# A change to a kernel

A Trainium2 kernel in Tile. Each change is traced through the code before it is run; then its result is given, and at the end why.

## The inputs

From the reference program:

~~~python
D_MODEL = 1024
BATCH = 1
SEQ = 512
DEPTH = 2
CHUNK = 64
HGRN_BLOCK = 16
SB_BLOCK = 128
N_EVEN = (DEPTH + 1) // 2
N_ODD = DEPTH // 2
A_HEADS = 4
A_DK = 128
A_DV = 128
A_QK = A_HEADS * A_DK
A_V = A_HEADS * A_DV
B_HEADS = 4
B_HD = 128
B_WIDTH = B_HEADS * B_HD
P_EVEN = 2 * A_QK + 2 * A_V + 3 * B_WIDTH
MIX_EVEN = A_V + B_WIDTH
C_HEADS = 8
C_DQK = 64
C_DV = 128
C_QK = C_HEADS * C_DQK
C_V = C_HEADS * C_DV
C_CONV = 4
P_ODD = 2 * C_QK + 2 * C_V + 2 * C_HEADS
FFN_DIM = 2816
FFN_CONV = 3
EPS = 1e-6
kernel_name = 'hybrid_hgrn2_stickbreak_mlstm_convglu'
_drawn_inputs = setup_inputs
def setup_inputs(seed: int = 0) -> dict:
    key = jax.random.key(seed)
    ks = jax.random.split(key, 24)
    def nrm(k, shape, scale):
        return jax.random.normal(k, shape, jnp.float32) * scale
    d = D_MODEL
    gate_b = jnp.concatenate([
        nrm(ks[13], (N_ODD, C_HEADS), 0.1),
        jnp.linspace(3.0, 6.0, C_HEADS, dtype=jnp.float32)[None, :] + nrm(ks[14], (N_ODD, C_HEADS), 0.1)], axis=-1)
    return {
        'x': nrm(ks[0], (BATCH, SEQ, d), 1.0),
        'c': nrm(ks[1], (BATCH, d), 1.0),
        'ada_w': nrm(ks[2], (DEPTH, d, 6 * d), 0.5 * d ** -0.5),
        'ada_b': nrm(ks[3], (DEPTH, 6 * d), 0.02),
        'norm_mix_g': 1.0 + nrm(ks[4], (DEPTH, d), 0.02),
        'norm_ffn_g': 1.0 + nrm(ks[5], (DEPTH, d), 0.02),
        'even_w_in': nrm(ks[6], (N_EVEN, d, P_EVEN), d ** -0.5),
        'even_w_out': nrm(ks[7], (N_EVEN, MIX_EVEN, d), MIX_EVEN ** -0.5),
        'hgrn_lb': nrm(ks[8], (N_EVEN, A_QK), 0.5),
        'hgrn_norm_g': 1.0 + nrm(ks[9], (N_EVEN, A_V), 0.02),
        'odd_w_in': nrm(ks[10], (N_ODD, d, P_ODD), d ** -0.5),
        'odd_conv_w': nrm(ks[11], (N_ODD, C_CONV, 2 * C_QK), C_CONV ** -0.5),
        'odd_conv_b': nrm(ks[12], (N_ODD, 2 * C_QK), 0.02),
        'odd_gate_b': gate_b,
        'odd_norm_g': 1.0 + nrm(ks[15], (N_ODD, C_V), 0.02),
        'odd_w_out': nrm(ks[16], (N_ODD, C_V, d), C_V ** -0.5),
        'ffn_w_in': nrm(ks[17], (DEPTH, d, 2 * FFN_DIM), d ** -0.5),
        'ffn_conv_w': nrm(ks[18], (DEPTH, FFN_CONV, FFN_DIM), FFN_CONV ** -0.5),
        'ffn_conv_b': nrm(ks[19], (DEPTH, FFN_DIM), 0.02),
        'ffn_w_out': nrm(ks[20], (DEPTH, FFN_DIM, d), FFN_DIM ** -0.5),
        'final_g': 1.0 + nrm(ks[21], (d,), 0.02),
    }
def setup_inputs(seed=0):
    import zlib
    import numpy as np
    out = dict(_drawn_inputs(seed))
    spreads = {}
    factors = {'norm_mix_g': 6.407,
     'norm_ffn_g': 6.259,
     'hgrn_norm_g': 8.0,
     'odd_conv_b': 64.0,
     'odd_norm_g': 200.0,
     'ffn_conv_b': 8.0,
     'final_g': 20.989}
    for name, (base, spread) in spreads.items():
        noise = np.random.default_rng([zlib.crc32(name.encode()), seed]).standard_normal(out[name].shape)
        drawn = base * np.exp(spread * noise) if base else spread * noise
        out[name] = jnp.asarray(drawn.astype(out[name].dtype))
    for name, factor in factors.items():
        out[name] = (out[name] * factor).astype(out[name].dtype)
    return out
~~~

## The kernel

This version passes the check below. Parts that the changes do not touch are left out, as marked.

~~~python
from contextlib import ExitStack, nullcontext
import concourse.bass as bass
import concourse.tile as tile
from concourse import mybir
from concourse.masks import make_identity
from concourse._compat import with_exitstack
F32 = mybir.dt.float32
F32R = mybir.dt.float32r
U8 = mybir.dt.uint8
AF = mybir.ActivationFunctionType
ALU = mybir.AluOpType
P = 128
D = 1024
T = 512
KD = D // P
NCH = T // P
F = 2816
NF = F // P
# ... lines 19 to 27 left out
                  ("fconv_w", 132), ("fconv_b", 44), ("gate_b", 1)):
    PAR[_name] = _n
    _n += _w
NPAR = _n
@with_exitstack
# ... lines 33 to 44 stand in the diff
    uid = [0]
    def nm(s):
        uid[0] += 1
        return f"{s}_{uid[0]}"
    def wt(name, shape=None, dt=F32):
        t = work.tile([P, 520], dt, tag="w", name=nm(name))
        if shape is None:
            return t[:, 0:T]
        n = 1
        for d in shape[1:]:
            n *= d
        t = t[:shape[0], 0:n]
        return t if len(shape) == 2 else t.rearrange("p (a b) -> p a b", a=shape[1])
    def ps_acc():
        return acc.tile([P, T], F32, tag="acc", name=nm("acc"))
    def ps_mx():
        return mxp.tile([P, T], F32, tag="mx", name=nm("mx"))
    def drain(gen, hooks=None):
        for i, _ in enumerate(gen):
            if hooks and i in hooks:
                hooks[i]()
# ... lines 66 to 95 left out
    def ada_chunk(layer, cb):
        a = wt("adaacc")
        before = ada_open[:]
        del ada_open[:]
        for k2 in range(4):
            r = adap.tile([P, 2, T], F32, tag="ada", name=nm("adaraw"))
            nc.sync.dma_start(r, ada_w[layer, k2 * 256:(k2 + 1) * 256, cb * 512:(cb + 1) * 512]
                              .rearrange("(k p) c -> p k c", p=P))
            for i2 in range(2):
# ... lines 105 to 107 left out
                else:
                    nc.vector.scalar_tensor_tensor(a, r[:, i2, :], cs[:, k:k + 1], a, op0=ALU.mult, op1=ALU.add)
            if k2 == 3 and before:
                ada_open.extend(before)
                ada_close()
            yield 0
        ada_open.append((layer, cb, a))
    ada_open = []
    def ada_close():
        while ada_open:
            layer, cb, a = ada_open.pop(0)
            ps = ps_mx()
            for j in range(4):
                nc.tensor.transpose(ps[:, j * P:(j + 1) * P], a[:, j * P:(j + 1) * P], ident)
            o = layer * 48 + cb * 4
            nc.vector.tensor_reduce(mod[:, o:o + 4], ps.rearrange("p (j r) -> p j r", j=4), mybir.AxisListType.X,
                                    ALU.add)
            nc.vector.tensor_add(mod[:, o:o + 4], mod[:, o:o + 4], pc("ada_b", o, 4))
    def ada_many(layer, chunks):
        for cb in chunks:
            yield from ada_chunk(layer, cb)
    def modc(layer, part, j):
        o = layer * 48 + part * 8 + j
        return mod[:, o:o + 1]
    def make_affine(layer, which, j0=0, n=KD):
        g = pc("mix_g" if which == 0 else "ffn_g", layer * 8 + j0, n)
# ... lines 134 to 153 stand in the diff
        nc.vector.tensor_copy(hi, src)
        nc.vector.tensor_sub(lo, src, hi.bitcast(F32))
        return hi, lo
    def mm3(out, ah, al, bh, bl, start, stop):
        nc.tensor.matmul(out, ah, bh, start=start, stop=False)
# ... lines 159 to 165 stand in the diff
                ts = slice(hf * 256, hf * 256 + 256)
# ... lines 167 to 174 stand in the diff
            return
        for s in range(tiles):
# ... lines 177 to 197 stand in the diff
        def __init__(self, t0, n, split=False):
            self.t0, self.n, self.count, self.split = t0, n, 0, split
            self.sl = slice(t0, t0 + n)
        def add(self, j):
            s = small.tile([P, 256], F32, tag="sq", name=nm("sq"))[:, :self.n]
            nc.scalar.activation(s, x[j][:, self.sl], AF.Square)
            self.count += 1
            if self.count == 1:
                self.acc = small.tile([P, 256], F32, tag="sqa", name=nm("sqa"), bufs=2)[:, :self.n]
                self.first = s
            elif self.count == 2:
                nc.gpsimd.tensor_add(self.acc, self.first, s)
            elif self.count < KD or not self.split:
# ... lines 211 to 215 left out
        def rstd(self):
            return rstd_of(self.ps, self.n // P)
    def ssq_of(parts, nt):
        ps = ps_mx()
        with behind():
            for t in range(nt):
                for i, s in enumerate(parts):
# ... lines 223 to 225 left out
    def rstd_of(ps, nt):
        v = small.tile([P, NCH], F32, tag="nv", name=nm("nv"))[:, :nt]
        nc.scalar.activation(v, ps[:, 0:nt], AF.Identity, bias=eps_t, scale=1.0 / D)
        r = small.tile([P, NCH], F32, tag="nr", name=nm("nr"))[:, :nt]
        nc.gpsimd.tensor_tensor(r, v, mhalf[:, :nt], op=ALU.pow)
        rb = ps_mx()
        with behind():
            for t in range(nt):
                nc.tensor.transpose(rb[:, t * P:(t + 1) * P], r[:, t:t + 1].to_broadcast([P, P]), ident)
        return rb[:, :nt * P]
    class Handoff:
        last = False
# ... lines 238 to 243 stand in the diff
                make_affine(self.layer, self.which)
# ... lines 245 to 265 stand in the diff
    def halves_out(w, row0, kn, acts, layer, which, hand, i0, i1, ksplit=None):
        cols = 512 if kn <= 4 else 256
        nb = cols // P
        n = D // cols
        held = {}
        hooks = hand.hooks(0, i0, i1)
        for hf in range(2):
            st = hand.st[hf] = Stat(hf * 256, 256, hand.last and hf == 1)
            done = 0
# ... lines 275 to 281 stand in the diff
                    ranges = [range(ksplit), range(ksplit, kn)]
                for ks_ in ranges:
                    for s in range(nb):
                        if pss[s] is None:
                            pss[s] = ps_acc()[:, :256]
# ... lines 287 to 294 stand in the diff
                        j = cb * nb + s
                        x_update(ps, layer, which, j, st.sl)
                        st.add(j)
                        if hf == 1 and done in hooks:
                            hooks[done]()
# ... lines 300 to 311 stand in the diff
        ssq = small.tile([P, NCH], F32, tag="hs", name=nm("hs"))
        for t in range(NCH):
            junk = small.tile([P, P], F32, tag="junk", name=nm("junk"), bufs=2)
            if scales is None:
                nc.scalar.activation(junk, ops_list[t], AF.Square, accum_out=ssq[:, t:t + 1])
            else:
                nc.scalar.activation(junk, ops_list[t], AF.Square, scale=scales[:, t:t + 1], accum_out=ssq[:, t:t + 1])
        r = small.tile([P, NCH], F32, tag="hr", name=nm("hr"))
        nc.gpsimd.tensor_scalar(r, ssq, P * EPS, None, op0=ALU.add)
        nc.gpsimd.tensor_tensor(r, r, mhalf, op=ALU.pow)
        return r
    def weave(chains, cover, width=2):
# ... lines 324 to 326 left out
        while active or pending:
            while len(active) < width and pending and pending[0][0]():
                active.append(pending.pop(0)[1]())
# ... lines 330 to 335 left out
            while n > 0 and not done:
# ... lines 337 to 342 left out
    def hgrn_head(hd, q, Q, f, k, va, sgs, out):
        ST = wt("ST", [P, NCH, P])
        dps = ps_mx()
        for c in range(NCH):
            s = slice(c * P, (c + 1) * P)
# ... lines 348 to 351 left out
        pb = f
        for l in range(LEVELS):
            m = 1 << l
            nb = P // (2 * m)
            lps = ps_mx()
            for c in range(NCH):
                s = slice(c * P, (c + 1) * P)
                qu = Q[:, s].rearrange("p (b two m) -> p b two m", two=2, m=m)[:, :, 1, :]
                nc.tensor.matmul(lps[:, c * 64:(c + 1) * 64].rearrange("p (b m) -> p b m", m=m), k[:, s], qu,
                                 start=True, stop=True)
            pv = pb[:, 0:T // m].rearrange("p (b two) -> p b two", two=2)
            nbt = nb * NCH
            Qv = Q.rearrange("p (b two m) -> p b two m", two=2, m=m)
            Kv = k.rearrange("p (b two m) -> p b two m", two=2, m=m)
            nc.vector.tensor_mul(Qv[:, :, 1, :], Qv[:, :, 1, :], pv[:, :, 0:1].to_broadcast([P, nbt, m]))
            nc.gpsimd.tensor_mul(Kv[:, :, 0, :], Kv[:, :, 0, :], pv[:, :, 1:2].to_broadcast([P, nbt, m]))
            pn = small.tile([P, 256], F32, tag="pb", name=nm("pb"))
            nc.gpsimd.tensor_mul(pn[:, 0:nbt], pv[:, :, 0], pv[:, :, 1])
            pb = pn
            nc.vector.copy_predicated(
                ST.rearrange("p c (b two m) -> p (c b) two m", two=2, m=m)[:, :, 1, :],
                masks[:, l, :].rearrange("p (b m) -> p b m", m=m),
                lps[:, 0:256].rearrange("p (b m) -> p b m", m=m))
            yield HG_STEP
        off = wt("off", [P, 2, P])
        offb = wt("offb", [P, 2, 256])
        p7 = ps_mx()
# ... lines 379 to 381 left out
        for i in range(2):
            nc.vector.tensor_scalar_mul(Q[:, (2 * i + 1) * P:(2 * i + 2) * P], Q[:, (2 * i + 1) * P:(2 * i + 2) * P],
                                        pb[:, 2 * i:2 * i + 1])
            nc.vector.tensor_scalar_mul(k[:, 2 * i * P:(2 * i + 1) * P], k[:, 2 * i * P:(2 * i + 1) * P],
                                        pb[:, 2 * i + 1:2 * i + 2])
        nc.scalar.copy(off, p7[:, 0:256].rearrange("p (a t) -> p a t", a=2))
        yield HG_STEP
        p8 = ps_mx()
# ... lines 390 to 392 left out
        nc.scalar.copy(offb, p8.rearrange("p (a t) -> p a t", a=2))
        yield HG_STEP
        ops = ps_mx()
        hs = slice(hd * P, (hd + 1) * P)
# ... lines 397 to 407 left out
        on = wt("on", [P, NCH, P])
# ... lines 409 to 420 left out
    def sb_head(hd, q, k, vb, out):
        sc = float(P) ** -0.5
        AT = [wt("AT") for _ in range(NCH)]
        for qb in range(NCH):
# ... lines 425 to 445 left out
            for kb in range(qb + 1):
                nc.scalar.copy(AT[kb][:, qb * P:(qb + 1) * P], tps[:, kb * P:(kb + 1) * P])
            yield SB_STEP // 2
        ops = ps_mx()
        hs = slice(hd * P, (hd + 1) * P)
        with behind():
            for kb in range(NCH):
                nc.tensor.matmul(ops[:, kb * P:], vb[kb][:, hs], AT[kb][:, kb * P:], start=(kb == 0), stop=(kb == NCH - 1),
                                 skip_group_check=True)
        hi = wt("obh", dt=F32R)
        lo = wt("obl", dt=F32R)
        nc.scalar.copy(hi, ops)
        nc.vector.tensor_sub(lo, ops, hi.bitcast(F32))
        out[4 + hd] = (hi, lo)
        yield 1
    def even_layer():
        w = even_w_in[0]
        h = [None] * KD
        va, vb = [None] * NCH, [None] * NCH
        qs, ks, ff, kk, qa, Qa = ([None] * 4 for _ in range(6))
        o = [None] * 8
        last_keep = [None]
        def keep(dst, i0, name):
            def sink(s, ps):
                dst[i0 + s] = wt(name)
                nc.scalar.copy(dst[i0 + s], ps)
                last_keep[0] = nc.cur_bb.bb.instructions[-1]
# ... lines 473 to 480 stand in the diff
            for k2 in range(4):
                r = adap.tile([P, 2, 2, 256], F32, tag="ada", name=nm("adaraw"))
                for part, c0 in ((0, D), (1, 0)):
                    nc.sync.dma_start(r[:, :, part, :], ada_w[0, k2 * 256:(k2 + 1) * 256, c0 + q * 256:c0 + (q + 1) * 256]
                                      .rearrange("(k p) c -> p k c", p=P))
                for i2 in range(2):
# ... lines 487 to 489 left out
                    elif k == 0:
                        nc.scalar.activation(a, r[:, 0], AF.Copy, scale=cs[:, 0:1])
                    else:
                        nc.vector.scalar_tensor_tensor(a, r[:, i2], cs[:, k:k + 1], a, op0=ALU.mult, op1=ALU.add)
        def conditioned(q):
            a = aq[q]
            ps = ps_mx()
            for j in range(4):
                nc.tensor.matmul(ps[:, j:j + 1], a[:, j // 2, (j % 2) * P:(j % 2 + 1) * P], ones1, start=True, stop=True)
            nc.vector.tensor_add(mod[:, 8 + 2 * q:10 + 2 * q], ps[:, 0:2], pc("ada_b", 8 + 2 * q, 2))
            nc.vector.tensor_add(mod[:, 2 * q:2 * q + 2], ps[:, 2:4], pc("ada_b", 2 * q, 2))
# ... lines 501 to 518 stand in the diff
            nc.scalar.activation(sq, x[j], AF.Square)
            if xx is None:
                xx = sq
            else:
                nc.vector.tensor_add(xx, xx, sq)
        conditioning(0)
        rb = rstd_of(ssq_of((xx,), NCH), NCH)
        vps = [ps_acc() for _ in range(NCH)]
        kps = [ps_mx() for _ in range(2)]
# ... lines 528 to 541 left out
        for t in range(NCH):
            keep(vb, 0, "vb")(t, vps[t])
        for t in range(2):
            keep(ks, 0, "kb")(t, kps[t])
# ... lines 546 to 586 left out
        nc.vector.tensor_scalar(oml, lb, -1.0, 1.0, op0=ALU.mult, op1=ALU.add)
        def cover():
            yield from fm_piece(w, 2048, h, keep(qs, 0, "qb"))
            yield from fm_piece(w, 2816, h, keep(ks, 2, "kb"))
            yield from fm_piece(w, 2304, h, keep(qs, 2, "qb"))
            yield from tm_block(w, 1024, h, keep(va, 0, "va"))
            yield from fm_piece(w, 512, h, f_sink(0))
            yield from fm_piece(w, 0, h, q_sink(0))
            yield from ada_many(0, (4,))
            yield from fm_piece(w, 1536, h, g_sink(0))
            yield from ada_many(0, (5,))
            yield from fm_piece(w, 768, h, f_sink(2))
            yield from ada_many(0, (6,))
            yield from fm_piece(w, 256, h, q_sink(2))
            yield from ada_many(0, (7,))
            yield from fm_piece(w, 1792, h, g_sink(2))
            yield from ada_many(0, (8, 9))
            yield from partial_out(even_w_out[0], 512, 4, o[4:], 0, 0)
        cov = cover()
        chains = [(lambda i=i: qs[i] is not None and ks[i] is not None,
                   lambda i=i: sb_head(i, qs[i], ks[i], vb, o)) for i in range(NHB)]
        chains += [(lambda i=i: qa[i] is not None,
                    lambda i=i: hgrn_head(i, qa[i], Qa[i], ff[i], kk[i], va, sgs, o)) for i in range(NHA)]
        weave(chains, cov)
        drain(cov)
        ada_close()
        return o
# ... lines 614 to 630 stand in the diff
        fg = wt("fg", [H, T])
        o = PAR["gate_b"]
        e = wt("e", [H, T])
        for gt, p0 in ((fg, 32), (ig, 0)):
            nc.scalar.activation(gt, gps[p0:p0 + H, :], AF.Identity, bias=par[p0:p0 + H, o:o + 1])
            nc.scalar.copy(e, gps[64 + p0:64 + p0 + H, :])
# ... lines 637 to 640 left out
        nc.vector.scalar_tensor_tensor(fg, fg, 0.0, e, op0=ALU.min, op1=ALU.subtract)
        b = wt("b", [H, T])
        rmask = wt("rmask", [H, T])
        nc.gpsimd.memset(rmask, 1.0)
        nc.gpsimd.memset(rmask[:, 0:T:P], 0.0)
        nc.vector.tensor_tensor_scan(b, rmask, fg, 0.0, op0=ALU.mult, op1=ALU.add)
        A = [wt("A", [H, T]) for _ in range(NCH)]
        base = wt("base", [H, T])
        nc.vector.tensor_sub(base, ig, b)
        M = wt("M", [H, T])
        prev = 0.0
        for ct in range(NCH):
            cs_ = slice(ct * P, (ct + 1) * P)
            nc.vector.tensor_tensor_scan(M[:, cs_], base[:, cs_], base[:, cs_], prev, op0=ALU.max, op1=ALU.max)
            end = b[:, (ct + 1) * P - 1:(ct + 1) * P]
            if ct + 1 < NCH:
# ... lines 657 to 659 left out
                src = base if ct == 0 else A[ct]
# ... lines 661 to 666 left out
    def gate_cols(rows):
# ... lines 668 to 678 left out
        with behind():
            for ct in range(NCH):
                for kb in range(ct + 1):
                    src = base if kb == ct else A[ct]
# ... lines 683 to 689 left out
        cols = const.tile([P, 144], F32, name="gcols")
# ... lines 691 to 694 left out
    def mlstm_head(hd, qk, va, gates, finish, before=None, pause=0):
# ... lines 696 to 699 left out
        cols, aidx, mo, eo = gates
# ... lines 701 to 714 left out
        for kb in range(NCH):
# ... lines 716 to 718 left out
            bs = slice(kb * P, (kb + 1) * P)
# ... lines 720 to 769 left out
    def odd_layer(hand):
# ... lines 771 to 782 left out
        def conv_sink(i0):
            def sink(s, ps):
# ... lines 785 to 787 left out
                for tap in range(3):
                    sh = 3 - tap
# ... lines 790 to 793 left out
        def silu(j):
# ... lines 795 to 797 left out
            src = cvs[j]
            parts = []
            low = wt("kl", dt=F32R) if j >= 4 else None
            for i in range(2):
                own, oth = slice(i * 64, i * 64 + 64), slice(64 - i * 64, 128 - i * 64)
                st = wt("stk", dt=F32R)
# ... lines 804 to 818 left out
        def finish(j, yT):
            if sig[j] is None and ogs[j] is not None:
                open_gates(range(j - j % 2, j - j % 2 + 2))
            if sig[j] is None:
                ys[j] = wt("yT")
                nc.scalar.copy(ys[j], yT)
                return
            nc.vector.scalar_tensor_tensor(sig[j], yT, gains[:, 4 + j:5 + j], sig[j], op0=ALU.mult, op1=ALU.mult)
            o[j] = split_act(sig[j], "oc")
        def open_gates(js):
            for j in js:
                if sig[j] is not None:
# ... lines 831 to 833 left out
            for j in js:
                if ys[j] is not None and o[j] is None:
                    finish(j, ys[j])
        drain(tm_block(w, 1024, h, v_sink(0)), hand.hooks(1, 8, 12))
        rows = odd_gates(h)
        drain(fm_piece(w, 0, h, conv_sink(0)))
        gates = []
        drain(fm_piece(w, 512, h, conv_sink(4)), {6: lambda: gates.extend(gate_cols(rows))})
        def silus(*js):
            for j in js:
                silu(j)
        silus(0, 4)
# ... lines 846 to 857 stand in the diff
        def ready(i):
            need = [cvs[i // 2], cvs[4 + i // 2], va[3][i // 4]]
            if i == 3:
                need += [cvs[2], cvs[6]]
            elif i > 3:
                need += cvs + ogs[:4] + [ys[3] if o[3] is None else o[3]]
            return all(n is not None for n in need)
        chains = [(lambda i=i: ready(i),
                   lambda i=i: mlstm_head(i, qk, va, gates, finish, befores.get(i), 4 if i < 2 else 0)) for i in range(NHC)]
        weave(chains, cov)
# ... lines 868 to 878 stand in the diff
                    ada_close()
        def act_a(fi, aps):
            c0t = wt("cv")
            o = layer * 66
            nc.scalar.activation(c0t, aps, AF.Identity, bias=pc("fconv_b", layer * 22 + fi),
                                 scale=pc("fconv_w", o + 44 + fi))
            nc.vector.scalar_tensor_tensor(c0t[:, 1:], aps[:, :T - 1], pc("fconv_w", o + 22 + fi),
                                           c0t[:, 1:], op0=ALU.mult, op1=ALU.add)
            nc.vector.scalar_tensor_tensor(c0t[:, 2:], aps[:, :T - 2], pc("fconv_w", o + fi),
                                           c0t[:, 2:], op0=ALU.mult, op1=ALU.add)
            return c0t
# ... lines 890 to 899 stand in the diff
                for s in range(2):
# ... lines 901 to 951 stand in the diff
    hand = Handoff(1, 1)
    drain(halves_out(odd_w_out[0], 512, 4, o[4:], 1, 0, hand, 1, 3, ksplit=3))
    class Final(Handoff):
        last = True
        def ssq(self, hf):
            self.st[hf].ssq()
        def mod(self, hf):
            st = self.st[hf]
            rb = st.rstd()
            for j0, j1 in ((0, 1), (1, 3), (3, 5), (5, 7), (7, 8)):
                t1 = wt("fin", [P, j1 - j0, st.n])
                for j in range(j0, j1):
                    nc.vector.scalar_tensor_tensor(t1[:, j - j0, :], x[j][:, st.sl], pc("final_g", j), rb,
                                                   op0=ALU.mult, op1=ALU.mult)
                nc.sync.dma_start(outT[j0 * P:j1 * P, st.sl].rearrange("(a p) t -> p a t", p=P), t1)
    fin = Final(0, 0)
    ffn(1, hand, ada_many(1, (10, 11)), fin)
    fin.ssq(1)
    fin.mod(1)
def kernel(**inputs):
# ... lines 972 to 974 left out
    from concourse import mybir as _mybir
    from concourse.bass_utils import run_bass_kernel_spmd as _run
    a = {k: _np.asarray(v) for k, v in inputs.items()}
    def cols(v):
# ... lines 979 to 1001 left out
    args = [nc.dram_tensor(k, v.shape, _mybir.dt.from_np(v.dtype), kind="ExternalInput").ap() for k, v in arrays.items()]
    args.append(nc.dram_tensor("outT", (D, T), _mybir.dt.float32, kind="ExternalOutput").ap())
# ... lines 1004 to 1007 left out
~~~

## The check

Each version is built for the chip and then run in the instruction-level simulator with its race detector on. The run must end, and the outputs must be finite and agree with the reference within bounds. A version can fail by a data race, a semaphore race, a deadlock, NaN or inf, wrong values, a read of memory that it has not written, or a refusal by the build. The simulator fills memory that was never written with NaN and refuses most reads of bytes that still belong to an earlier tile. Tile gives a tile its slot at its first write; tiles of one tag take their slots in the order in which the code first writes them, while other ready work may be reordered; a deadlock over slots is found when the kernel is built.

## Change 1, to the kernel above

~~~diff
--- before.py
+++ after.py
@@ -33,12 +33,11 @@
 def trunk(ctx: ExitStack, tc: tile.TileContext, xT, par_d, masks_d, ada_w, even_w_in, even_w_out,
           odd_w_in, odd_w_out, ffn_w_in, ffn_w_out, outT):
     nc = tc.nc
-    NW, NR, NS, NA = 45, 2, 3, 3
+    NW, NR, NA = 72, 4, 2
     const = ctx.enter_context(tc.tile_pool(name="const", bufs=1))
     work = ctx.enter_context(tc.tile_pool(name="work", bufs=NW))
     rawp = ctx.enter_context(tc.tile_pool(name="rawp", bufs=NR))
     adap = ctx.enter_context(tc.tile_pool(name="adap", bufs=NA))
-    wsp = ctx.enter_context(tc.tile_pool(name="wsp", bufs=NS))
     small = ctx.enter_context(tc.tile_pool(name="small", bufs=4))
     acc = ctx.enter_context(tc.tile_pool(name="acc", bufs=4, space=bass.MemoryType.PSUM))
     mxp = ctx.enter_context(tc.tile_pool(name="mxp", bufs=4, space=bass.MemoryType.PSUM))
@@ -134,20 +133,46 @@
         o = layer * 48 + (1 if which == 0 else 4) * 8 + j0
         i = layer * 2 + which
         nc.vector.scalar_tensor_tensor(affA[:, i, j0:j0 + n], mod[:, o:o + n], 1.0, g, op0=ALU.add, op1=ALU.mult)
-    def load_split(srcs, kn, cols, name="w", pool_lo=False):
-        n = kn * cols
-        raw = rawp.tile([P, 2048], F32, tag="raw", name=nm(name + "raw"))[:, :n]
-        hi = wsp.tile([P, 2048], F32R, tag="wh", name=nm(name + "h"))[:, :n]
-        lo = wsp.tile([P, 2048], F32R, tag="wl", name=nm(name + "l"))[:, :n]
+    class Weights:
+        def __init__(self, ku, cw, pieces):
+            self.ku, self.cw, self.pieces = ku, cw, pieces
+        def get(self, k, cl):
+            hi, lo = self.pieces[k // self.ku]
+            o = k % self.ku * self.cw
+            cl = slice(o + cl.start, o + cl.stop)
+            return hi[:, cl], lo[:, cl]
+    def load_raw(srcs, kn, cols, name):
+        raw = rawp.tile([P, 1024], F32, tag="raw", name=nm(name + "raw"))[:, :kn * cols]
         r3 = raw.rearrange("p (k c) -> p k c", k=kn)
         o = 0
         for src in srcs:
             wd = src.shape[1]
             nc.sync.dma_start(r3[:, :, o:o + wd], src.rearrange("(k p) c -> p k c", p=P))
             o += wd
-        nc.scalar.copy(hi, raw)
-        (nc.gpsimd if pool_lo else nc.vector).tensor_sub(lo, raw, hi.bitcast(F32))
-        return hi.rearrange("p (k c) -> p k c", k=kn), lo.rearrange("p (k c) -> p k c", k=kn)
+        return raw
+    def split_w(src, name, view=None, pool_lo=False):
+        hi = wt(name + "h", dt=F32R)[:, :512]
+        lo = wt(name + "l", dt=F32R)[:, :512]
+        n = 1
+        for d in src.shape[1:]:
+            n *= d
+        h, l = hi[:, :n], lo[:, :n]
+        if len(src.shape) == 3:
+            h, l = (t.rearrange("p (k c) -> p k c", k=src.shape[1]) for t in (h, l))
+        nc.scalar.copy(h, src)
+        (nc.gpsimd if pool_lo else nc.vector).tensor_sub(l, src, h.bitcast(F32))
+        return hi, lo
+    def load_split(srcs, kn, cols, name="w", pool_lo=False):
+        kr = 1024 // cols
+        ku = min(512 // cols, kn)
+        pieces = []
+        for k0 in range(0, kn, kr):
+            k1 = min(k0 + kr, kn)
+            raw = load_raw([src[k0 * P:k1 * P, :] for src in srcs], k1 - k0, cols, name)
+            for u in range(0, k1 - k0, ku):
+                n = min(ku, k1 - k0 - u)
+                pieces.append(split_w(raw[:, u * cols:(u + n) * cols], name, pool_lo=pool_lo))
+        return Weights(ku, cols, pieces)
     def split_act(src, name):
         hi = wt(name + "h", dt=F32R)
         lo = wt(name + "l", dt=F32R)
@@ -159,7 +184,7 @@
         nc.tensor.matmul(out, ah, bl, start=False, stop=False)
         nc.tensor.matmul(out, al, bh, start=False, stop=stop)
     def fm_piece(w, c0, h, sink, tiles=2, halves=False):
-        wh, wl = load_split([w[:, c0:c0 + tiles * P]], KD, tiles * P)
+        wp = load_split([w[:, c0:c0 + tiles * P]], KD, tiles * P)
         pss = [ps_acc() for _ in range(tiles)] if halves else None
         if halves:
             for hf in range(2):
@@ -167,8 +192,7 @@
                 for s in range(tiles):
                     sl = slice(s * P, (s + 1) * P)
                     for k in range(KD):
-                        mm3(pss[s][:, ts], wh[:, k, sl], wl[:, k, sl], h[k][0][:, ts], h[k][1][:, ts],
-                            k == 0, k == KD - 1)
+                        mm3(pss[s][:, ts], *wp.get(k, sl), h[k][0][:, ts], h[k][1][:, ts], k == 0, k == KD - 1)
                         yield 1
             for s in range(tiles):
                 sink(s, pss[s])
@@ -177,21 +201,20 @@
             ps = ps_acc()
             sl = slice(s * P, (s + 1) * P)
             for k in range(KD):
-                mm3(ps, wh[:, k, sl], wl[:, k, sl], h[k][0], h[k][1], k == 0, k == KD - 1)
+                mm3(ps, *wp.get(k, sl), h[k][0], h[k][1], k == 0, k == KD - 1)
                 yield 1
             sink(s, ps)
     def tm_block(w, c0, h, sink):
-        a = load_split([w[0:512, c0:c0 + 512]], 4, 512)
-        b = load_split([w[512:1024, c0:c0 + 512]], 4, 512)
+        wp = load_split([w[:, c0:c0 + 512]], KD, 512)
         for t in range(NCH):
             ps = ps_acc()
             ts = slice(t * P, (t + 1) * P)
             for k in range(KD):
-                wh, wl = a if k < 4 else b
+                wh, wl = wp.get(k, slice(0, 512))
                 ah, al = h[k]
-                nc.tensor.matmul(ps, ah[:, ts], wh[:, k % 4, :], start=(k == 0), stop=False)
-                nc.tensor.matmul(ps, ah[:, ts], wl[:, k % 4, :], start=False, stop=False)
-                nc.tensor.matmul(ps, al[:, ts], wh[:, k % 4, :], start=False, stop=(k == KD - 1))
+                nc.tensor.matmul(ps, ah[:, ts], wh, start=(k == 0), stop=False)
+                nc.tensor.matmul(ps, ah[:, ts], wl, start=False, stop=False)
+                nc.tensor.matmul(ps, al[:, ts], wh, start=False, stop=(k == KD - 1))
                 yield 1
             sink(t, ps)
     class Stat:
@@ -238,6 +261,7 @@
         def __init__(self, layer, which):
             self.layer, self.which = layer, which
             self.h = [None] * KD
+            self.t1s = [None] * KD if which == 1 else None
             self.st = [None, None]
         def ssq(self, hf):
             if hf == 0:
@@ -245,21 +269,32 @@
             self.st[hf].ssq()
         def mod(self, hf):
             st = self.st[hf]
-            modulate(self.layer, self.which, self.h, st.rstd(), st.sl)
+            modulate(self.layer, self.which, self.h, st.rstd(), st.sl, t1s=self.t1s)
         def hooks(self, hf, i0, i1):
             return {i0: lambda: self.ssq(hf), i1: lambda: self.mod(hf)}
-    def modulate(layer, which, h, rb, sl, js=range(KD)):
+    def modulate(layer, which, h, rb, sl, js=range(KD), t1s=None):
         i = layer * 2 + which
+        n = sl.stop - sl.start
         for j in js:
-            if h[j] is None:
-                h[j] = (wt("hh", dt=F32R), wt("hl", dt=F32R))
-            hi, lo = h[j][0][:, sl], h[j][1][:, sl]
-            n = sl.stop - sl.start
-            t1 = small.tile([P, 512], F32, tag="t1", name=nm("t1"), bufs=3)[:, :n]
+            sh = modc(layer, 0 if which == 0 else 3, j)
+            if t1s is None:
+                if h[j] is None:
+                    h[j] = (wt("hh", dt=F32R), wt("hl", dt=F32R))
+                hi, lo = h[j][0][:, sl], h[j][1][:, sl]
+                t1 = wt("t1")[:, :n]
+            else:
+                if h[j] is None:
+                    h[j] = []
+                    t1s[j] = wt("hf")
+                both = wt("hhl", [P, 2, 256], dt=F32R)
+                hi, lo = both[:, 0, :], both[:, 1, :]
+                h[j].append((hi, lo))
+                t1 = t1s[j][:, sl]
             nc.vector.scalar_tensor_tensor(t1, x[j][:, sl], affA[:, i, j:j + 1], rb, op0=ALU.mult, op1=ALU.mult)
-            sh = modc(layer, 0 if which == 0 else 3, j)
             nc.scalar.activation(hi, t1, AF.Identity, bias=sh)
             nc.vector.scalar_tensor_tensor(lo, t1, sh, hi.bitcast(F32), op0=ALU.add, op1=ALU.subtract)
+            if t1s is not None:
+                nc.gpsimd.tensor_scalar(t1, t1, sh, 0.0, op0=ALU.add, op1=ALU.add)
     def x_update(ps, layer, which, j, sl=slice(0, T)):
         g = modc(layer, 2 if which == 0 else 5, j)
         nc.vector.scalar_tensor_tensor(x[j][:, sl], ps, g, x[j][:, sl], op0=ALU.mult, op1=ALU.add)
@@ -275,7 +310,7 @@
             for cb in (range(n) if hf == 0 else reversed(range(n))):
                 if hf == 0 or cb + 3 < n:
                     held[cb] = load_split([w[row0:row0 + kn * P, cb * cols:(cb + 1) * cols]], kn, cols)
-                wh, wl = held[cb]
+                wp = held[cb]
                 pss = [None] * nb
                 ranges = [range(kn)]
                 if hf == 0 and cb == 0 and ksplit:
@@ -287,8 +322,7 @@
                         ps = pss[s]
                         cl = slice(s * P, (s + 1) * P)
                         for k in ks_:
-                            mm3(ps, wh[:, k, cl], wl[:, k, cl], acts[k][0][:, st.sl], acts[k][1][:, st.sl],
-                                k == 0, k == kn - 1)
+                            mm3(ps, *wp.get(k, cl), acts[k][0][:, st.sl], acts[k][1][:, st.sl], k == 0, k == kn - 1)
                             yield 1
                         if ks_[-1] != kn - 1:
                             continue
@@ -300,12 +334,12 @@
                         done += 1
     def partial_out(w, row0, kn, acts, layer, which):
         for cb in range(2):
-            wh, wl = load_split([w[row0:row0 + kn * P, cb * 512:(cb + 1) * 512]], kn, 512)
+            wp = load_split([w[row0:row0 + kn * P, cb * 512:(cb + 1) * 512]], kn, 512)
             for s in range(4):
                 ps = ps_acc()
                 cl = slice(s * P, (s + 1) * P)
                 for k in range(kn):
-                    mm3(ps, wh[:, k, cl], wl[:, k, cl], acts[k][0], acts[k][1], k == 0, k == kn - 1)
+                    mm3(ps, *wp.get(k, cl), acts[k][0], acts[k][1], k == 0, k == kn - 1)
                     yield 1
                 x_update(ps, layer, which, cb * 4 + s)
     def head_rstd(ops_list, scales=None):
@@ -473,8 +507,11 @@
             return sink
         ws = {}
         def w_load(q):
-            rows = slice(q * 256, q * 256 + 256)
-            ws[q] = load_split([w[rows, 3072:3584], w[rows, 2560:2816]], 2, 768, pool_lo=True)
+            rows = [slice(q * 256 + i * P, q * 256 + (i + 1) * P) for i in range(2)]
+            ws[q] = []
+            for r in rows:
+                raw = load_raw([w[r, 3072:3584], w[r, 2560:2816]], 1, 768, "w")
+                ws[q].append((split_w(raw[:, 0:512], "w", pool_lo=True), split_w(raw[:, 512:768], "w", pool_lo=True)))
         aq = {}
         def conditioning(q):
             a = aq[q] = wt("qa", [P, 2, 256])
@@ -501,18 +538,16 @@
             make_affine(0, 0, 2 * q, 2)
             modulate(0, 0, h, rb, slice(0, T), (2 * q, 2 * q + 1))
         def products(q, ps_):
-            wh, wl = ws[q]
             for i in range(6):
                 for kq in range(2):
                     k = 2 * q + kq
                     s0, s1 = (k == 0 and ps_ == 0), (k == KD - 1 and ps_ == 2)
                     act = h[k][1 if ps_ == 1 else 0]
-                    wt_ = wl if ps_ == 2 else wh
+                    wt_ = ws[q][kq][0 if i < 4 else 1][1 if ps_ == 2 else 0]
                     if i < 4:
-                        nc.tensor.matmul(vps[i], act[:, i * P:(i + 1) * P], wt_[:, kq, 0:512], start=s0, stop=s1)
+                        nc.tensor.matmul(vps[i], act[:, i * P:(i + 1) * P], wt_, start=s0, stop=s1)
                     else:
-                        nc.tensor.matmul(kps[i - 4], wt_[:, kq, 512 + (i - 4) * P:512 + (i - 3) * P], act,
-                                         start=s0, stop=s1)
+                        nc.tensor.matmul(kps[i - 4], wt_[:, (i - 4) * P:(i - 3) * P], act, start=s0, stop=s1)
         xx = None
         for j in range(KD):
             sq = wt("sq")
@@ -614,17 +649,19 @@
     def odd_gates(h):
         w = odd_w_in[0]
         graw = small.tile([P, 128], F32, tag="graw", name="graw", bufs=1).rearrange("p (k c) -> p k c", k=KD)
-        gw = wsp.tile([P, 2048], F32R, tag="wh", name="gw")[:, 0:1024].rearrange("p (k c) -> p k c", k=KD)
+        gws = [wt("gw", [P, 4, P], dt=F32R) for _ in range(2)]
         nc.sync.dma_start(graw, w[:, 3072:3088].rearrange("(k p) c -> p k c", p=P))
-        nc.vector.memset(gw.bitcast(F32), 0.0)
-        for o in range(2):
-            hi, lo = (gw[:, :, p0 + o * 32:p0 + o * 32 + 8] for p0 in (0, 64))
-            nc.vector.tensor_copy(hi, graw[:, :, o * 8:o * 8 + 8])
-            nc.vector.tensor_sub(lo, graw[:, :, o * 8:o * 8 + 8], hi.bitcast(F32))
+        for i, gw in enumerate(gws):
+            nc.vector.memset(gw.bitcast(F32), 0.0)
+            for o in range(2):
+                hi, lo = (gw[:, :, p0 + o * 32:p0 + o * 32 + 8] for p0 in (0, 64))
+                gr = graw[:, i * 4:i * 4 + 4, o * 8:o * 8 + 8]
+                nc.vector.tensor_copy(hi, gr)
+                nc.vector.tensor_sub(lo, gr, hi.bitcast(F32))
         gps = ps_acc()
         for part in range(2):
             for k in range(KD):
-                nc.tensor.matmul(gps, gw[:, k, :], h[k][part], start=(part == k == 0),
+                nc.tensor.matmul(gps, gws[k // 4][:, k % 4, :], h[k][part], start=(part == k == 0),
                                  stop=(part == 1 and k == KD - 1))
         H = NHC
         ig = wt("ig", [H, T])
@@ -846,12 +883,18 @@
         befores = {1: lambda: silus(1, 5), 3: lambda: silus(2, 6), 4: lambda: open_gates(range(4)),
                    5: lambda: silus(3, 7)}
         def cover():
+            yield from ada_many(1, (4,))
             yield from fm_piece(w, 2048, h, og_sink(0))
+            yield from ada_many(1, (5,))
             yield from tm_block(w, 1536, h, v_sink(1))
             yield from fm_piece(w, 768, h, conv_sink(6))
+            yield from ada_many(1, (6,))
             yield from fm_piece(w, 256, h, conv_sink(2))
+            yield from ada_many(1, (7,))
             yield from fm_piece(w, 2304, h, og_sink(2))
+            yield from ada_many(1, (8,))
             yield from fm_piece(w, 2560, h, og_sink(4))
+            yield from ada_many(1, (9,))
             yield from fm_piece(w, 2816, h, og_sink(6))
             yield from partial_out(odd_w_out[0], 0, 4, o[:4], 1, 0)
         cov = cover()
@@ -868,11 +911,79 @@
         drain(cov)
         ada_close()
         return o
+    ORDER = ("X1", "X5", "Y1", "Y5", "X6", "Y6", "X2", "X7", "Y2", "Y7", "X3", "X4", "Y3", "Y4")
+    LEAD, FETCH = 6, 16
+    class Seven:
+        def __init__(self, w, c0, bs, name):
+            self.w, self.c0, self.bs, self.name = w, c0, bs, name
+            self.raw = None
+            self.pieces = {}
+            self.ps = {}
+            self.v = [None, None]
+        def fetch(self):
+            if self.raw is None:
+                self.raw = [load_raw([self.w[i * 512:(i + 1) * 512, self.c0:self.c0 + 256]], 4, 256, self.name)
+                            .rearrange("p (k c) -> p k c", k=4) for i in range(2)]
+        def q(self, m, k):
+            return self.raw[k][:, :, m * P:(m + 1) * P]
+        def sum(self, a, b, op):
+            s = wt("ws", [P, 4, P])
+            nc.gpsimd.tensor_tensor(s, a, b, op=op)
+            return s
+        def prep(self, n):
+            self.fetch()
+            if n == 1:
+                src = self.q(0, 0)
+            elif n == 2:
+                src = self.q(0, 1)
+            elif n == 4:
+                src = self.q(1, 1)
+            elif n == 5:
+                src = self.s1 = self.sum(self.q(1, 0), self.q(1, 1), ALU.add)
+            elif n == 6:
+                src = self.s2 = self.sum(self.s1, self.q(0, 0), ALU.subtract)
+            elif n == 7:
+                src = self.sum(self.q(0, 0), self.q(1, 0), ALU.subtract)
+            else:
+                src = self.sum(self.q(0, 1), self.s2, ALU.subtract)
+            self.pieces[n] = split_w(src, self.name)
+        def run(self, n):
+            r = {1: "a", 6: "a", 7: "a", 4: "a", 5: "b", 3: "b", 2: "c"}[n]
+            first = n in (1, 5, 2)
+            if first:
+                self.ps[r] = (ps_mx() if r == "c" else ps_acc())[:, :256]
+            ps = self.ps[r]
+            hi, lo = self.pieces.pop(n)
+            for kk in range(4):
+                ks = slice(kk * P, (kk + 1) * P)
+                bh, bl = self.bs[n][kk]
+                nc.tensor.matmul(ps, hi[:, ks], bh, start=first and kk == 0, stop=False, skip_group_check=True)
+                nc.tensor.matmul(ps, hi[:, ks], bl, start=False, stop=False, skip_group_check=True)
+                nc.tensor.matmul(ps, lo[:, ks], bh, start=False, stop=kk == 3, skip_group_check=True)
+            a = self.ps["a"]
+            if n == 1:
+                self.p = wt("pp", [P, 2, 256])
+                nc.scalar.copy(self.p[:, 0, :], a)
+            elif n == 5:
+                nc.scalar.copy(self.p[:, 1, :], ps)
+            elif n == 6:
+                self.u2 = wt("u2")[:, :256]
+                nc.scalar.copy(self.u2, a)
+            elif n == 2:
+                self.v[0] = wt("v")
+                nc.vector.tensor_add(self.v[0][:, 0:256], ps, self.p[:, 0, :])
+            elif n == 7:
+                self.v[1] = wt("v")
+                nc.vector.tensor_add(self.v[1][:, 256:512], a, self.p[:, 1, :])
+            elif n == 3:
+                nc.vector.tensor_add(self.v[0][:, 256:512], ps, self.u2)
+            else:
+                nc.scalar.copy(self.v[1][:, 0:256], a)
     def ffn(layer, hand, side, out):
         h = hand.h
         w = ffn_w_in[layer]
         wd = ffn_w_out[layer]
-        groups = ((0, 8), (8, 8), (16, 6))
+        groups = ((0, 6), (6, 6), (12, 6), (18, 4))
         def take(n):
             for _ in range(n):
                 if next(side, None) is None:
@@ -890,10 +1001,11 @@
         def act_g(c0t, gps):
             nc.scalar.activation(c0t, c0t, AF.Gelu_apprx_tanh)
             nc.vector.tensor_mul(c0t, c0t, gps)
-            return split_act(c0t, "act")
-        def mms(ps, wt_, sl, ts):
-            for k in range(KD):
-                mm3(ps[:, ts], wt_[0][:, k, sl], wt_[1][:, k, sl], h[k][0][:, ts], h[k][1][:, ts], k == 0, k == KD - 1)
+            hi = wt("acth", dt=F32R)
+            lo = wt("actl", dt=F32R)
+            nc.scalar.copy(hi, c0t)
+            nc.vector.tensor_sub(lo, c0t, hi.bitcast(F32))
+            return hi, lo
         def first_half(pss, wa, wg):
             for hf in range(2):
                 ts = slice(hf * 256, hf * 256 + 256)
@@ -901,51 +1013,86 @@
                     sl = slice(s * P, (s + 1) * P)
                     for ps, wt_ in ((pss[s][0], wa), (pss[s][1], wg)):
                         for k in range(KD):
-                            mm3(ps[:, ts], wt_[0][:, k, sl], wt_[1][:, k, sl], h[k][0][:, ts], h[k][1][:, ts],
-                                k == 0, k == KD - 1)
+                            mm3(ps[:, ts], *wt_.get(k, sl), *h[k][hf], k == 0, k == KD - 1)
                             yield 1
-        full = slice(0, T)
-        for gi, (f0, fn) in enumerate(groups):
-            acts = []
-            for fp in range(fn // 2):
-                c0 = (f0 + 2 * fp) * P
-                wa = load_split([w[:, c0:c0 + 256]], 8, 256, "wa")
-                wg = load_split([w[:, F + c0:F + c0 + 256]], 8, 256, "wg")
-                if gi == 0 and fp == 0:
-                    pss = [(ps_acc(), ps_acc()) for _ in range(2)]
-                    drain(first_half(pss, wa, wg), hand.hooks(1, 6, 15))
-                    for s in range(2):
-                        acts.append(act_g(act_a(f0 + s, pss[s][0]), pss[s][1]))
-                else:
-                    for s in range(2):
-                        sl = slice(s * P, (s + 1) * P)
-                        aps = ps_acc()
-                        mms(aps, wa, sl, full)
-                        c0t = act_a(f0 + 2 * fp + s, aps)
-                        gps = ps_acc()
-                        mms(gps, wg, sl, full)
-                        acts.append(act_g(c0t, gps))
-                take((5, 3)[layer])
-            if gi < 2:
-                for cb in range(4):
-                    wo = load_split([wd[f0 * P:(f0 + fn) * P, cb * 256:(cb + 1) * 256]], fn, 256, "wd")
+        wa = load_split([w[:, 0:256]], 8, 256, "wa")
+        wg = load_split([w[:, F:F + 256]], 8, 256, "wg")
+        pss = [(ps_acc(), ps_acc()) for _ in range(2)]
+        drain(first_half(pss, wa, wg), hand.hooks(1, 6, 15))
+        acts = [act_g(act_a(s, pss[s][0]), pss[s][1]) for s in range(2)]
+        bs = {n: [] for n in range(1, 8)}
+        for kk in range(4):
+            f0, f1 = hand.t1s[kk], hand.t1s[kk + 4]
+            b11, b12, b21, b22 = f0[:, 0:256], f0[:, 256:512], f1[:, 0:256], f1[:, 256:512]
+            u = wt("tu", [P, 2, 256])
+            v = wt("tv", [P, 2, 256])
+            nc.vector.tensor_sub(u[:, 0, :], b12, b11)
+            nc.vector.tensor_sub(v[:, 0, :], b22, b12)
+            nc.vector.tensor_sub(u[:, 1, :], b22, u[:, 0, :])
+            nc.vector.tensor_sub(v[:, 1, :], b21, u[:, 1, :])
+            for t, ns in ((u, (5, 6)), (v, (7, 4))):
+                hi = wt("th", [P, 2, 256], dt=F32R)
+                lo = wt("tl", [P, 2, 256], dt=F32R)
+                nc.scalar.copy(hi, t)
+                nc.vector.tensor_sub(lo, t, hi.bitcast(F32))
+                for i, n in enumerate(ns):
+                    bs[n].append((hi[:, i, :], lo[:, i, :]))
+            bs[1].append(h[kk][0])
+            bs[2].append(h[kk + 4][0])
+            bs[3].append(h[kk + 4][1])
+        jobs = []
+        acts_of = {0: acts}
+        def set_jobs(fi):
+            blocks = {"X": Seven(w, fi * P, bs, "wa"), "Y": Seven(w, F + fi * P, bs, "wg")}
+            def post(gi):
+                take((3, 3)[layer])
+                for s in range(2):
+                    acts_of.setdefault(gi, []).append(act_g(act_a(fi + s, blocks["X"].v[s]), blocks["Y"].v[s]))
+            gi = min(fi // 6, 3)
+            for i, name in enumerate(ORDER):
+                b, n = blocks[name[0]], int(name[1])
+                jobs.append((b.fetch if i < 4 else None, lambda b=b, n=n: b.prep(n), lambda b=b, n=n: b.run(n),
+                             (lambda gi=gi: post(gi)) if i == len(ORDER) - 1 else None))
+        def out_jobs(gi):
+            f0, fn = groups[gi]
+            for cb in range(4):
+                st = {}
+                def prep(cb=cb, st=st):
+                    st["w"] = load_split([wd[f0 * P:(f0 + fn) * P, cb * 256:(cb + 1) * 256]], fn, 256, "wd")
+                def run(cb=cb, st=st):
                     for s in range(2):
                         sl = slice(s * P, (s + 1) * P)
                         ps = ps_mx()
                         for k in range(fn):
-                            mm3(ps, wo[0][:, k, sl], wo[1][:, k, sl], acts[k][0], acts[k][1], k == 0, k == fn - 1)
+                            mm3(ps, *st["w"].get(k, sl), *acts_of[gi][k], k == 0, k == fn - 1)
                         x_update(ps, layer, 1, cb * 2 + s)
-            else:
-                drain(side)
-                ada_close()
-                drain(halves_out(wd, f0 * P, fn, acts, layer, 1, out, 0, 2))
+                jobs.append((None, prep, run, None))
+        for fi in range(2, NF, 2):
+            set_jobs(fi)
+            if fi in (4, 10, 16):
+                out_jobs(fi // 6)
+        nf = npr = 0
+        for j, (_, _, run, post) in enumerate(jobs):
+            while nf < min(j + FETCH, len(jobs)):
+                if jobs[nf][0]:
+                    jobs[nf][0]()
+                nf += 1
+            while npr < min(j + LEAD, len(jobs)):
+                jobs[npr][1]()
+                npr += 1
+            run()
+            if post:
+                post()
+        drain(side)
+        ada_close()
+        drain(halves_out(wd, 18 * P, 4, acts_of[3], layer, 1, out, 0, 2))
     HG_STEP, SB_STEP, ML_STEP, HG_T, SB_T, ML_T, ML_A = 2, 2, 3, 5, 2, 3, 4
     o = even_layer()
     hand = Handoff(0, 1)
     drain(halves_out(even_w_out[0], 0, 4, o[:4], 0, 0, hand, 2, 3))
     def side0():
         yield from ada_many(0, (10, 11))
-        yield from ada_many(1, range(10))
+        yield from ada_many(1, range(4))
     nxt = Handoff(1, 0)
     ffn(0, hand, side0(), nxt)
     o = odd_layer(nxt)
~~~

### Trace

1. Hunks in order.
 - Pools: `NW, NR, NA = 72, 4, 2`, and `wsp` is removed.
 - `Weights`, `load_raw`, `split_w`, `load_split`: raw tiles become [128,1024] under tag "raw". Split pieces become `wt` tiles under tag "w".
 - `fm_piece`, `tm_block`, `halves_out`, `partial_out`: operands come through `wp.get`.
 - `Handoff.t1s` and `modulate`: for `which == 1`, per-half `hhl` tiles and fp32 `hf` tiles.
 - `w_load`, `products`: 1x768 raws, each split in two pieces.
 - `odd_gates`: two `gw` tiles of tag "w".
 - Odd `cover`: takes the layer-1 ada chunks 4 to 9.
 - `Seven`: seven products per 2x2 block, PSUM regions a and b from `acc`, c from `mx`.
 - `ffn`: groups of 6, 6, 6, 4, and a job list with `LEAD, FETCH = 6, 16`.
 - `side0`: layer-1 chunks 0 to 3.

2. Does SBUF still fit? Before: work 45 x 2080 = 93600, rawp 2 x 8192 = 16384, adap 3 x 4096 = 12288, wsp 6 x 8192 = 49152, `t1` 3 x 2048 = 6144, total 177568 bytes. After: 72 x 2080 = 149760, rawp 4 x 4096 = 16384, adap 8192, total 174336. The changed pools shrink by 3232 bytes.

3. Is piece indexing right? For kn=8, cols=256: `kr`=4, `ku`=2. k=7 gives piece 3, offset 256, and `cl` up to 512. For kn=6 the second raw holds two k-rows and one piece, so k=5 gives `pieces[2]`, offset 256. For cols=512: `kr`=2, `ku`=1, piece k. For the first even products, `ws[q][kq][0]` is 512 wide and `[1]` is written for 256 columns; reads reach column 256 only. All read bytes are written.

4. Is the seven-product algebra right? `q(m,k)` is A_mk. `u[:,0]`=B12-B11, `u[:,1]`=B22-that, `v[:,0]`=B22-B12, `v[:,1]`=B21-`u[:,1]`. Products 5, 6, 7, 4 pair with A21+A22, `s1`-A11, A11-A21, A22. Region a runs P1, +P6, +P7, +P4, which is C21 at the end. `v[0]` gets P2+P1 and P5+P3+U2. `v[1]` gets U3+P5 and the final a. These are the four correct blocks.

5. Do the accumulations survive the reads between them? `start=first and kk == 0` clears bits only at products 1, 5 and 2. Each region has its own bank, and the Trainium skill's PSUM page allows a synchronised mid-group read and gives `last_mm` no effect. X and Y use four `acc` banks, and c uses `mx`. The next pair's first bank is free by X4's copy, which precedes it in code. Closed by the `r` table. `nc.gpsimd.tensor_tensor` and `tensor_scalar` here have SBUF operands only.

6. Are jobs and activations matched? `set_jobs(2)` is jobs 0-13, `set_jobs(4)` 14-27, `out_jobs(0)` 28-31, `set_jobs(6)` 32-45. The post of job 27 appends activations 4 and 5 before run 28 reads six of them. No lookup goes past the list.

7. Do the raw slots allow this order? `fetch` loads `for i in range(2)`, two raws per block, so X and Y take four, the whole of `NR = 4`. Fetches are attached to jobs `i < 4`: X at the first, Y at the third.
 First trips, j=0: `while nf < min(j + FETCH, ...)` reaches jobs 0-15, which fetches X and Y of fi=2 and X of fi=4; j=1 fetches Y of fi=4. The fi=4 raws wait for the fi=2 raws. Those are released by the fi=2 preps, and no other raw tile lies between. Those preps need no later raw, so this wait ends.

8. A middle trip, around the output jobs. Job 32 (X of fi=6) is fetched when j+16 > 32, at j=17. Job 34 (Y) is fetched at j=19. Job 28's `prep`, the first `wd` `load_split`, is issued when j+6 > 28, at j=23. Job 32's `prep` is issued at j=27. The code order of tag "raw" is therefore: fi=4 (four tiles), fi=6 (four tiles), then `wd` cb=0 (two tiles), cb=1 and so on.
 First writes keep that order within the tag. Once the fi=4 raws are released, the fi=6 raws fill all four slots. The first `wd` raw then needs one of them back.

9. Who releases a fi=6 raw? Its readers are the preps of jobs 32-45. X `raw[0]` is read by preps 1, 6, 2, 7, 3 and X `raw[1]` by 5, 7, 4; Y is the same. A release needs all of a tile's readers, hence X4 or X3 at the least.

10. Can those preps run before the `wd` raw? X1's prep is `split_w`, which first-writes `wt` tiles of tag "w"; `sum` also writes `wt` tiles. The `wd` pieces come from the same `split_w` and the same tag "w", and were issued earlier, at j=23 to 26. Their first write is `nc.scalar.copy(h, src)` with `src` the `wd` raw. Tag "w" keeps code order, so the fi=6 prep tiles cannot be first-written before the `wd` pieces.
 The cycle: `wd` raw DMA waits for a raw slot; the slot waits for the fi=6 preps; they wait their turn in tag "w" behind the `wd` pieces; those wait for the `wd` raw DMA. No free "w" slot breaks it, because what is missing is a raw slot.

11. Might an earlier tile leave a raw slot spare? Four fi=6 tiles precede the `wd` tile, and there are exactly four slots. `self.raw` is fetched once, and nothing drops the tiles before the late preps. The cycle stands on every schedule. It recurs at `out_jobs(1)` and `out_jobs(2)`.

12. Other places. The odd `cover` still generates chunks 4-9 before `ada_close()`; layer 1's mod parts for the even-index norm come from chunks 0-3, covering parts 0 and 1. `ada_chunk` keeps its accumulator in a `wt` tile with 72 slots. The `gws` tiles are memset whole before use. No earlier fault appears in the printed lines; lines 105-107 and others are left out.

13. Weighing: indexing, algebra and PSUM use close. The raw-slot cycle in layer 0's ffn is certain by the slot order and is met while the kernel is being built, before any value exists. The forecast is a deadlock over slots.

Verdict before the run: it deadlocks (chance of passing: 6 in 100).

### Result

The version deadlocked.

~~~text
DeadlockException: Deadlock detected!
Tile adaraw_953_4484 (needed by I-4485, InstDMACopy from kernel.py::101) is waiting for a slot of tag 'ada' of pool 'adap' (bufs=2); all of that tag's slots are held by adaraw_870_3994, adaraw_871_3998.
Tile wdraw_833_3855 (needed by I-3856, InstDMACopy from kernel.py::150) is waiting for a slot of tag 'raw' of pool 'rawp' (bufs=4); all of that tag's slots are held by waraw_806_3731, waraw_807_3733, wgraw_815_3773, wgraw_816_3775.
If the tiles on a line above must be live at the same time, raise bufs= for their tag or give some of them another tag.
  line 1151, in kernel: with _tile.TileContext(nc) as tc:
~~~

## Trying a fix

Steps 7 to 10 found it: `wdraw_833` is the first output raw, and `waraw_806`, `waraw_807`, `wgraw_815`, `wgraw_816` are the four fi=6 raws filling `bufs=4`. `adaraw_953` waits on tag 'ada' downstream. Output raws must be fetched in job order, as the blocks' are.

~~~diff
--- before.py
+++ after.py
@@ -1058,6 +1058,16 @@
             for cb in range(4):
                 st = {}
-                def prep(cb=cb, st=st):
-                    st["w"] = load_split([wd[f0 * P:(f0 + fn) * P, cb * 256:(cb + 1) * 256]], fn, 256, "wd")
+                def fetch(cb=cb, st=st):
+                    st["raw"] = []
+                    for k0 in range(0, fn, 4):
+                        k1 = min(k0 + 4, fn)
+                        src = wd[(f0 + k0) * P:(f0 + k1) * P, cb * 256:(cb + 1) * 256]
+                        st["raw"].append((k1 - k0, load_raw([src], k1 - k0, 256, "wd")))
+                def prep(st=st):
+                    pieces = []
+                    for kn, raw in st["raw"]:
+                        for u in range(0, kn, 2):
+                            pieces.append(split_w(raw[:, u * 256:(u + 2) * 256], "wd"))
+                    st["w"] = Weights(2, 256, pieces)
                 def run(cb=cb, st=st):
                     for s in range(2):
@@ -1067,5 +1077,5 @@
                             mm3(ps, *st["w"].get(k, sl), *acts_of[gi][k], k == 0, k == fn - 1)
                         x_update(ps, layer, 1, cb * 2 + s)
-                jobs.append((None, prep, run, None))
+                jobs.append((fetch, prep, run, None))
         for fi in range(2, NF, 2):
             set_jobs(fi)
~~~

Raw tiles now come in the order fi=4, `wd` cb=0 to 3, fi=6, the order of the preps. Four slots hold one block pair, so each raw waits only on earlier preps. No tile is added. The risk is tag "w": around job 28 about 71 of 72 slots are live (28 operands, 24 `wd` pieces, 12 activations, block and ada tiles), and left-out lines may hold more. Run 28 writes no "w" tile and frees six. Chance of passing: 73 in 100.

The patched version read memory that it had not written, or went out of bounds.

~~~text
RuntimeError: Attempt to read data for sbuf tensor mod_112 (id: 22) accessed memory that's uninitialized
~~~

### A second try, on top of the first

The slot deadlock is gone and a fault that it hid shows: `mod` is read uninitialized; the message names no columns. In layer 0, run 28, the first output job, calls `x_update`, which reads part 5, written from chunks 10 and 11. A chunk yields four times and is closed at the next chunk's fourth step, so chunk 10 needs 8 steps and chunk 11 needs 12. Before run 28 only the posts of fi=2 and fi=4 step `side`: `take((3, 3)[layer])` gives 6. The old first group took 4 x 5. The change shortened the groups, set 3 and dropped the first pair's take. Layer 1 has the same slip: closing chunk 11 needs a ninth, exhausting step. Three takes of 4 and 3 supply 12 and 9, spread over the pairs.

~~~diff
--- before.py
+++ after.py
@@ -1021,4 +1021,5 @@
         drain(first_half(pss, wa, wg), hand.hooks(1, 6, 15))
         acts = [act_g(act_a(s, pss[s][0]), pss[s][1]) for s in range(2)]
+        take((4, 3)[layer])
         bs = {n: [] for n in range(1, 8)}
         for kk in range(4):
@@ -1046,5 +1047,5 @@
             blocks = {"X": Seven(w, fi * P, bs, "wa"), "Y": Seven(w, F + fi * P, bs, "wg")}
             def post(gi):
-                take((3, 3)[layer])
+                take((4, 3)[layer])
                 for s in range(2):
                     acts_of.setdefault(gi, []).append(act_g(act_a(fi + s, blocks["X"].v[s]), blocks["Y"].v[s]))
~~~

At run 28 layer 0 has made 12 steps, closing chunks 10 and 11; layer 1 has made 9, whose last ends in `ada_close()`. Both counts are exact. Layer 0's other chunks finish within its 24 steps and an exhausting one, before `drain(side)`. At most one adaptation accumulator stays open at job 28, so tag "w" gains no load. What remains is the accuracy of the seven-product sums, and slot use in left-out lines; neither has been shown by a run. Chance of passing: 77 in 100.

The patched version passed the check.

The passing run confirms the two patches together. No run tested the take counts alone, and the patched version was not run on a chip. It cures both faults and keeps the 16-job raw prefetch; it gives up the change's three layer-0 steps per pair. "Output raws must be fetched in job order" is too strong: where SBUF has room, a raw slot beyond the four that the fi=6 raws hold would let the output raws through one at a time, and their pieces would then be written. The second try says that slot use had not been shown by a run. The first patched version reached the simulator, so it had already been built without a deadlock over slots.

## Why change 1 failed

Two rules bear on the case, and the first alone gives the reported deadlock; the second gives the read of `mod` that the deadlock hid. The first is the stated one on slots: tiles of one tag are first written in code order. Loads and the pieces made from them lie on two tags, so their orders have to agree unless the raw tag keeps a spare slot. Before the change `load_split` wrote a raw tile and its two `wsp` tiles in one call, so no raw tile was prefetched past another's split.

The second rule is that a read counts only what earlier code has written. A chunk reaches `mod` in `ada_close`, and a chunk's generator calls that only for the chunk before it, so producing a chunk is not enough. The reader's place has to come after the closing step. Before the change the first output block followed four takes of a longer group: 20 steps in layer 0 and 12 in layer 1, against the 12 and 9 needed. Shorter groups moved the reader forward, but three takes at the old counts would still have made 15 and 9 steps, which is enough. Dropping the first pair's take leaves 10 and 6, and the count of 3 brings layer 0 down to 6 as well.

On a chip. The build stops while the instructions are being ordered, so no program exists and nothing reaches a chip.

The trace in hindsight. The forecast of a slot deadlock was right. Steps 8 to 10 decided it, and j=17, 19, 23 and 27 all recount correctly.

Step 9 is false in "X `raw[0]` is read by preps 1, 6, 2, 7, 3 and X `raw[1]` by 5, 7, 4". `q` indexes `self.raw[k]`, so `raw[0]` serves preps 1, 5, 6, 7 and `raw[1]` serves 5, 2, 3, 4. Its "hence X4 or X3 at the least" is therefore false for `raw[0]`, whose last reader is prep 7. The cycle is unaffected, since each of those preps sits behind the `wd` pieces.

Step 12 says the odd `cover` "still generates chunks 4-9"; this change put them there. Its "No earlier fault appears in the printed lines" holds, because the read of part 5 fails only in a run. The trace followed the `mod` parts that the norms read, and never counted the `take` steps before run 28. That fault comes later than the build's deadlock, so the forecast did not need it, but a repair did.

The failing result confirmed the raw-slot wait. It did not test the recurrence claimed in step 11. The patched version's pass supports the closures on algebra, indexing and PSUM within the check's bounds.

To carry over. When a prefetch distance is added for some loads of a shared tag, list the first writes of the raw tag and of the tag its consumers write. If loads issued later on the first have pieces issued earlier on the second, count whether the slots held by the prefetched tiles leave one spare. When loop groups are shortened, or steps of a side generator are dropped or reduced, also recount how many steps of each side generator come before the first reader of its results, up to the step that writes them.
